# A change to a kernel

A Trainium2 kernel in raw Bass for eight cores. Each change is traced through the code before it is run; then its result is given, and at the end why.

## The inputs

From the reference program:

~~~python
D_MODEL = 1024
BATCH = 8
SEQ = 4096
DEPTH = 1
DA_HEADS = 4
DA_V_DIM = D_MODEL // (2 * DA_HEADS)
DA_HEAD_DIM = DA_V_DIM // 2
A_QK = DA_HEADS * 2 * DA_HEAD_DIM
A_V = DA_HEADS * DA_V_DIM
Q_BLOCK = 128
GLA_HEADS = 4
GLA_DV = D_MODEL // (2 * GLA_HEADS)
GLA_DK = GLA_DV // 2
B_QK = GLA_HEADS * GLA_DK
B_V = GLA_HEADS * GLA_DV
GLA_GATE_RANK = 16
GLA_TAU = 16.0
GLA_CHUNK = 64
RMS_EPS = 1e-6
SPLITS = (A_QK, A_QK, A_V, A_V,
          B_QK, B_QK, B_V, B_V, GLA_GATE_RANK,
          D_MODEL, D_MODEL)
D_IN = sum(SPLITS)
kernel_name = 'hybrid_diffattn_gla_gated_merge'
def setup_inputs(seed: int = 0) -> dict:
    key = jax.random.key(seed)
    ks = jax.random.split(key, 16)
    L = DEPTH
    nrm = jax.random.normal
    f32 = jnp.float32
    return {
        'x': nrm(ks[0], (BATCH, SEQ, D_MODEL), f32),
        'g_pre': 1.0 + 0.05 * nrm(ks[1], (L, D_MODEL), f32),
        'w_in': nrm(ks[2], (L, D_MODEL, D_IN), f32) * D_MODEL ** -0.5,
        'lam_q1': 0.1 * nrm(ks[3], (L, DA_HEAD_DIM), f32),
        'lam_k1': 0.1 * nrm(ks[4], (L, DA_HEAD_DIM), f32),
        'lam_q2': 0.1 * nrm(ks[5], (L, DA_HEAD_DIM), f32),
        'lam_k2': 0.1 * nrm(ks[6], (L, DA_HEAD_DIM), f32),
        'g_sub_a': 1.0 + 0.05 * nrm(ks[7], (L, DA_V_DIM), f32),
        'w_alpha': nrm(ks[8], (L, GLA_GATE_RANK, B_QK), f32) * GLA_GATE_RANK ** -0.5,
        'b_alpha': 0.1 * nrm(ks[9], (L, B_QK), f32),
        'g_sub_b': 1.0 + 0.05 * nrm(ks[10], (L, GLA_DV), f32),
        'w_up_a': nrm(ks[11], (L, A_V, D_MODEL), f32) * A_V ** -0.5,
        'w_up_b': nrm(ks[12], (L, B_V, D_MODEL), f32) * B_V ** -0.5,
        'w_out': nrm(ks[13], (L, D_MODEL, D_MODEL), f32) * D_MODEL ** -0.5,
        'g_post': 1.0 + 0.05 * nrm(ks[14], (L, D_MODEL), f32),
    }
~~~

## The kernel

This version passes the check below. Parts that the changes do not touch are left out, as marked.

~~~python
import math
from contextlib import ExitStack
import numpy as np
import ml_dtypes
import concourse.bass as bass
import concourse.mybir as mybir
from concourse.bass_utils import run_bass_kernel_spmd
F32 = mybir.dt.float32
BF16 = mybir.dt.bfloat16
AF = mybir.ActivationFunctionType
ALU = mybir.AluOpType
AX = mybir.AxisListType
S = 4096
D = 1024
T = 512
NT = S // T
DIN = 5648
EPS = 1e-6
LAM_INIT = 0.8 - 0.6 * math.exp(-0.3 * 0)
SLOPES = [2.0 ** (-8.0 * (h + 1) / 4) for h in range(4)]
C_QA, C_KA, C_VA, C_ZA, C_QB, C_VB, C_ZB, C_LR, C_GA, C_GB = 0, 512, 1024, 1536, 2048, 2560, 3072, 3584, 3600, 4624
W_QA, W_KA, W_VA, W_ZA, W_QK, W_VB, W_ZB, W_G, W_U, W_O = 0, 1, 2, 3, 4, 5, 6, 7, 11, 13
PLAIN_COL = {W_QA: C_QA, W_KA: C_KA, W_VA: C_VA, W_ZA: C_ZA, W_QK: C_QB, W_VB: C_VB, W_ZB: C_ZB}
NCHUNK = 15
EXP_SHIFT = 20.0
NORM_LIMIT = 134.0
TURN_X = lambda t: t >= 2
TURN_K = lambda t: t >= 1
TURN_B = lambda t: t >= 1
TURN_A = lambda t: 1 <= t < NT - 1
REACH = [int((104.0 + 2 * 137.0 / 8 + 127 * s) / (128 * s)) for s in SLOPES]
ENGS = ("pe", "act", "dve", "pool", "sp")
SEM_LAT = 0.15
class _Buf:
    __slots__ = ("pool", "seq", "i", "users", "left", "before")
    def __init__(self, pool, seq):
        self.pool = pool
        self.seq = seq
        self.i = None
        self.users = []
        self.left = 0
        self.before = ()
class _Op:
    __slots__ = ("eng", "alts", "fn", "deps", "bufs", "is_dma", "sem", "val", "needs_inc", "prio", "idx", "mode", "atom", "table",
                 "stream", "pre", "nleft", "succ", "start", "fin", "ready", "nbytes")
class _Prog:
    def __init__(self):
        self.ops = []
        self.last_writer = {}
        self.readers = {}
        self.stream = None
        self.work = {}
        self.early_key = None
        self.pools, self.fifo, self.made, self.given, self.base, self.limit = {}, {}, {}, {}, {}, {}
    def pool(self, name, n, fifo=True, early=0):
        self.pools[name] = [None] * (n + early)
        self.base[name] = n
        self.limit[name] = None
        self.fifo[name] = fifo
        self.made[name] = 0
        self.given[name] = 0
    def close(self, name):
        self.limit[name] = self.made[name]
    def at(self, *stream):
        self.stream = stream
    def buf(self, pool):
        self.made[pool] += 1
        return _Buf(pool, self.made[pool] - 1)
    def op(self, alts, fn, reads=(), writes=(), dma=None, nbytes=0, mode=None, atom=None, claim=(), after=(), table=None):
        o = _Op()
        o.alts, o.fn, o.eng = alts, fn, None
        o.is_dma, o.nbytes = dma is not None, nbytes
        o.sem, o.val, o.needs_inc = dma, 0, o.is_dma
        o.idx, o.mode, o.atom, o.table = len(self.ops), mode, atom, table
        o.stream = self.stream
        o.prio = self.work.get(o.stream, 0.0)
        if "pe" in alts:
            self.work[o.stream] = o.prio + alts["pe"][0]
        o.succ, o.start, o.fin, o.ready = [], 0.0, 0.0, 0.0
        deps = {}
        for k in reads:
            w = self.last_writer.get(k)
            if w is not None:
                deps[w.idx] = (w, 0)
        for k in writes:
            for r in self.readers.get(k, ()):
                deps.setdefault(r.idx, (r, 1))
            w = self.last_writer.get(k)
            if w is not None and deps.get(w.idx, (w, 9))[1] != 0:
                deps[w.idx] = (w, 2)
        deps.pop(o.idx, None)
        o.deps = list(deps.values())
        pre = {}
        for k in after:
            for r in self.readers.get(k, ()):
                pre[r.idx] = r
            w = self.last_writer.get(k)
            if w is not None:
                pre[w.idx] = w
        o.pre = [r for i, r in pre.items() if i not in deps]
        o.bufs = []
        if self.early_key is not None and any(
                isinstance(b, _Buf) and b.pool in ("w", "xa", "hb") for b in [k[0] if isinstance(k, tuple) else k for k in list(reads) + list(writes)]):
            self.readers.setdefault("vxdone", []).append(o)
            self.readers.setdefault("xrdone", []).append(o)
            self.readers.setdefault("ytdone", []).append(o)
        for k in list(reads) + list(writes) + list(claim):
            b = k[0] if isinstance(k, tuple) else k
            if isinstance(b, _Buf) and b not in o.bufs:
                o.bufs.append(b)
                b.users.append(o)
                b.left += 1
        for k in reads:
            self.readers.setdefault(k, []).append(o)
        for k in writes:
            self.last_writer[k] = o
            self.readers[k] = []
        self.ops.append(o)
        return o
    def schedule(self):
        ops = self.ops
        free = dict.fromkeys(ENGS, 0.0)
        avail = {e: [] for e in ENGS}
        pools = self.pools
        dma_free = 0.0
# ... lines 126 to 128 left out
        atoms = {}
        for o in ops:
            b, e = o.stream[:2]
            o.prio = b + (e - b) * o.prio / max(self.work.get(o.stream, 0.0), 0.01)
            o.nleft = len(o.deps) + len(o.pre)
            for d, _ in o.deps:
                d.succ.append(o)
            for d in o.pre:
                d.succ.append(o)
            if o.atom is not None:
                atoms[o.atom] = atoms.get(o.atom, 0) + 1
        for o in ops:
            if o.nleft == 0:
                for e in o.alts:
                    avail[e].append(o)
        order = []
        def place(pool):
            best, bt = None, 0.0
            late = self.limit[pool] is not None and self.given[pool] >= self.limit[pool]
            for i, b in enumerate(pools[pool][:self.base[pool]] if late else pools[pool]):
                if b is None:
                    return i, 0.0
                if b.left == 0:
                    t = max(u.fin for u in b.users) + SEM_LAT
                    if best is None or t < bt:
                        best, bt = i, t
            return best, bt
        while len(order) < len(ops):
            best = None
            placed = {}
            for e in ENGS:
                ef = free[e]
                for o in avail[e]:
                    if e == "pe" and lock is not None and o.atom != lock:
                        continue
                    st = o.ready if o.ready > ef else ef
                    if best is not None and st > best[0]:
                        continue
                    if len(o.alts) > 1 and any(max(o.ready, free[a]) + o.alts[a][0] < st + o.alts[e][0] for a in o.alts):
                        continue
                    ok = True
                    for b in o.bufs:
                        if b.i is None:
                            if self.fifo[b.pool] and b.seq != self.given[b.pool]:
                                ok = False
                                break
                            if b.pool not in placed:
                                placed[b.pool] = place(b.pool)
                            i, t = placed[b.pool]
                            if i is None:
                                ok = False
                                break
                            st = max(st, t)
                        else:
                            for u in b.before:
                                if u.fin + SEM_LAT > st:
                                    st = u.fin + SEM_LAT
                    if not ok:
                        continue
                    key = (st, o.prio, o.idx)
                    if best is None or key < best[:3]:
                        best = (st, o.prio, o.idx, o, e)
            if best is None: self.report(avail)
            assert best is not None, ("stuck", len(order), [(e, [x.idx for x in avail[e]][:5]) for e in ENGS])
            st, _, _, o, e = best
            for b in o.bufs:
                if b.i is None:
                    i, _t = place(b.pool)
                    old = pools[b.pool][i]
                    b.before = list(old.users) if old is not None else ()
                    b.i = i
                    pools[b.pool][i] = b
                    self.given[b.pool] += 1
                if b.before:
                    o.deps.extend((u, 1) for u in b.before)
                b.left -= 1
            for a in o.alts:
                avail[a].remove(o)
            occ, tail = o.alts[e]
            if e == "pe" and o.mode != pe_mode:
                st += 0.1
                pe_mode = o.mode
            if e == "act" and o.table is not None and o.table != table:
                st += 1.29
                table = o.table
            o.eng, o.start = e, st
            free[e] = st + occ
            if o.is_dma:
                dma_free = max(dma_free, free[e]) + o.nbytes / 300e3
                o.fin = dma_free + 1.8
            else:
                o.fin = free[e] + tail
            if e == "pe" and o.atom is not None:
                if lock is None:
                    lock, lock_left = o.atom, atoms[o.atom]
                lock_left -= 1
                if lock_left == 0:
                    lock = None
            order.append(o)
            for s in o.succ:
                s.nleft -= 1
                if s.nleft == 0:
                    r = 0.0
                    for d, _ in s.deps:
                        if d.eng == "pe" and "pe" in s.alts:
                            t = d.start
                        elif "pe" in s.alts:
                            t = d.fin + 0.11
                        else:
                            t = d.fin + SEM_LAT
                        r = max(r, t)
                    s.ready = r
                    for a in s.alts:
                        avail[a].append(s)
        self.ops = order
        self.span = max(o.fin for o in order)
    def report(self, avail):
        for nm, bs in self.pools.items():
            print(nm, [(b.seq, b.left, b.users[0].idx) if b else None for b in bs], "given", self.given[nm])
        for e in ENGS:
            for x in avail[e][:5]:
                print(e, x.idx, [(b.pool, b.seq, b.i) for b in x.bufs])
    def bodies(self, sem_of):
        ops = self.ops
        def waits(o, d, kind):
            if d.is_dma or d.eng != o.eng:
                return True
            return o.eng in ("act", "dve", "pool")
        for o in ops:
            for d, kind in o.deps:
                if not d.is_dma and waits(o, d, kind):
                    d.needs_inc = True
        cnt = dict.fromkeys(ENGS, 0)
        dcnt = {}
        for o in ops:
            if o.is_dma:
                name = o.sem()
                dcnt[name] = dcnt.get(name, 0) + 16
                o.sem, o.val = sem_of(name), dcnt[name]
            elif o.needs_inc:
                cnt[o.eng] += 1
                o.sem, o.val = sem_of(o.eng), cnt[o.eng]
        known = {e: {} for e in ENGS}
        at_issue = {}
        waits_of = {}
        for n, o in enumerate(ops):
            kn = known[o.eng]
            need = []
            for d in sorted((d for d, kind in o.deps if waits(o, d, kind)), key=lambda d: -at_issue[d.idx][0]):
                if kn.get(id(d.sem), 0) >= d.val:
                    continue
                need.append((d.sem, d.val))
                for k, v in at_issue[d.idx][1].items():
                    if kn.get(k, 0) < v:
                        kn[k] = v
                kn[id(d.sem)] = max(kn.get(id(d.sem), 0), d.val)
            waits_of[o.idx] = need
            at_issue[o.idx] = (n, dict(kn) if o.needs_inc else None)
        def make(eng_name):
            my_ops = [o for o in ops if o.eng == eng_name]
            def body(e):
                for o in my_ops:
                    need = {}
                    for sem, v in waits_of[o.idx]:
                        need[id(sem)] = (sem, max(v, need.get(id(sem), (None, 0))[1]))
                    for sem, v in need.values():
                        e.wait_ge(sem, v)
                    ins = o.fn(e)
                    if o.needs_inc and ins is not None:
                        ins.then_inc(o.sem, 16 if o.is_dma else 1)
            return body
        return {eng_name: make(eng_name) for eng_name in ENGS}
def _pe(n):
    return {"pe": (max(n / 2400.0 + 0.0025, 0.025), 0.17)}
def _dve(n, rate=1.0, scalars=0):
    return (0.068 + 0.06 * scalars + n / rate / 960.0, 0.095)
def _act(n, psum=False):
    return ((0.051 if psum else 0.093) + n / 1200.0, 0.115)
def _pool(n):
    return (0.25 + n / 350.0, 0.05)
def _build(ntiles=NT):
    nc = bass.Bass("TRN2", target_bir_lowering=False, dynamic_dma_scratch_size=1024)
    def din(name, shape, dt=F32):
        return nc.dram_tensor(name, shape, dt, kind="ExternalInput").ap()
# ... lines 313 to 324 left out
    out = nc.dram_tensor("out", [S, D], F32, kind="ExternalOutput").ap()
    wsc = nc.dram_tensor("wsc", [NCHUNK, 128, 4096], BF16).ap()
    with ExitStack() as es:
        def SB(name, shape, dt):
            return es.enter_context(nc.sbuf_tensor("sb_" + name, shape, dt))
        def PSM(name, shape, dt):
            return es.enter_context(nc.psum_tensor("ps_" + name, shape, dt))
        KT = SB("KT", [128, 4, S], BF16)
        V = SB("V", [128, 4 * NT, 4, 130], BF16)
        NW = 3
        NWX = 2
        vx = V[:, 2 * NT:4 * NT, :, :].rearrange("p g h c -> p (g h c)")
        wbuf = [SB(f"wbuf{i}", [128, 4096], BF16) for i in range(NW)] + [vx[:, i * 4096:(i + 1) * 4096] for i in range(NWX)]
        wlr = SB("wlr", [128, 8, 32], BF16)
        walpha = SB("walpha", [128, 256], BF16)
        xr = [SB(f"xr{i}", [128, 1024], F32) for i in range(2)]
        xa = [SB(f"xa{i}", [128, 1024], F32) for i in range(2)] + xr
        hT = [SB(f"hT{i}", [128, 8, T], BF16) for i in range(2)]
        QT = [SB(f"QT{i}", [128, 4, T], BF16) for i in range(2)]
# ... lines 344 to 350 left out
        NTMP = 5
# ... lines 352 to 365 left out
        NPT = 4
        PT = [SB(f"PT{i}", [128, 2, T], BF16) for i in range(NPT)]
        NO = 4
# ... lines 369 to 383 left out
        NST = 4
        statA, statF, statB, statE = ([SB(f"stat{c}{i}", [128, 12], F32) for i in range(NST)] for c in "AFBE")
        lamv = tmp[0][:, 0:256]
        lamt = tmp[0][:, 256:384]
        wlr_st = tmp[1][:, 0:128].rearrange("p (kc c) -> p kc c", kc=8)
        walpha_st = tmp[1][:, 128:384]
        NSTG = 8
        stg = [KT[:, i // 2, 2048 + (i % 2) * 1024:2048 + (i % 2 + 1) * 1024].bitcast(F32) for i in range(NSTG)]
        sqk = SB("sqk", [128, 2, T], BF16)
        block2 = SB("block2", [128, 2, 32], BF16)
        ones = SB("ones", [128, 128], BF16)
        norm = SB("norm", [128, NT + 2], F32)
        okay = SB("okay", [128, 1], BF16)
        flag = SB("flag", [128, 1], mybir.dt.int32)
        qk = PSM("qk", [128, 4, 512], F32)
        acc = [PSM(f"acc{i}", [128, 512], F32) for i in range(2)]
        NPG = 2
        pg = [PSM(f"pg{i}", [128, 512], F32) for i in range(NPG)]
        def program(tag, near):
            P = _Prog()
            for nm, n in (("pg", NPG), ("w", NW), ("xa", 2), ("xr", 2), ("hb", 2), ("tmp", NTMP), ("PT", NPT), ("oaf", NO), ("otmp", 2),
                          ("statA", NST), ("statF", NST), ("statB", NST), ("statE", NST), ("stg", NSTG), ("gatedB", 2)):
                P.pool(nm, n, nm not in ("pg", "tmp"), {"w": NWX, "xa": 2, "hb": 4}.get(nm, 0))
            sems = {}
            def sem_of(name):
                if name not in sems:
                    sems[name] = es.enter_context(nc.semaphore(f"s{tag}_{name}"))
                return sems[name]
            for nm in ENGS:
                sem_of(nm)
            for nm in (["cst0", "cst1", "cst2"] + [f"stg{i}" for i in range(NSTG)] + [f"wld{i}" for i in range(NW + NWX)] + [f"wst{i}" for i in range(NW + NWX)]
                       + [f"xa{i}" for i in range(4)] + [f"xr{i}" for i in range(2)] + [f"sxr{i}" for i in range(2)] + [f"sxa{i}" for i in range(2)] + ["ko0", "ko1"]
                       + [f"th{i}" for i in range(6)] + ["tk0", "tk1", "tb0", "tb1"] + [f"ta{i}" for i in range(4)]):
                sem_of(nm)
            def ptr(b):
                return pg[b.i][:, :].bitcast(BF16).rearrange("p (n c) -> p n c", c=128)
            def load(fn_out, src, sem, writes, nbytes, reads=()):
                return P.op({"sp": (0.38, 0.0)}, lambda e: e.dma_start(out=fn_out(), in_=src), reads=reads, writes=writes, dma=sem,
                            nbytes=nbytes)
            def copy(out_f, in_f, reads, writes, n, psum=True, bf_in=False, engs=("dve", "act")):
                alts = {}
                if "dve" in engs:
                    alts["dve"] = _dve(n, (2.0 if bf_in else 1.0) if psum else 2.0)
                if "act" in engs:
                    alts["act"] = _act(n, psum)
                if "pool" in engs:
                    alts["pool"] = _pool(n)
                def fn(e):
                    if e is nc.scalar:
                        return e.activation(out=out_f(), in_=in_f(), func=AF.Copy)
                    return e.tensor_copy(out=out_f(), in_=in_f())
                return P.op(alts, fn, reads=reads, writes=writes)
            def turn(out_f, in_f, reads, writes, sem, nbytes):
                return P.op({"sp": (0.6, 0.0)}, lambda e: e.dma_start_transpose(out=out_f(), in_=in_f()), reads=reads, writes=writes, dma=sem,
                            nbytes=2 * nbytes)
            def mm(out_f, lhsT, rhs, start, stop, n, reads, writes, mode="full", atom=None, claim=(), after=(), **kw):
                lf = lhsT if callable(lhsT) else (lambda: lhsT)
                rf = rhs if callable(rhs) else (lambda: rhs)
                return P.op(_pe(n), lambda e: e.matmul(out=out_f(), lhsT=lf(), rhs=rf(), start=start, stop=stop, **kw),
                            reads=reads, writes=writes, mode=mode, atom=atom, claim=claim, after=after)
            def transpose(out_f, in_f, reads, writes, after=()):
                return P.op(_pe(128), lambda e: e.transpose(out=out_f(), in_=in_f(), identity=ident[:]), reads=list(reads) + ["ident"],
                            writes=writes, mode="full", after=after)
            consts = ((ident[:], ident_d, "ident", 0), (smalls[:], smalls_d, "smalls", 0),
                      (eft[:], ef_d, "eft", 1), (lamv, lamv_d, "lamv", 1), (tri4[:], tri_d, "tri4", 1),
                      (rmask[:], rmask_d, "rmask", 1), *((walpha_st[32 * j:32 * j + 16, :], w_alpha, f"wast{j}", 1) for j in range(4)),
                      (wlr_st, w_in[:, C_LR:C_LR + 16].rearrange("(kc p) c -> p kc c", p=128), "wlrst", 1), (gpost[:], gpost_d, "gpost", 2))
            for n in range(3):
                P.at((-3, -0.95, -0.3)[n], 0)
                keys = []
                for dst, src, key, m in consts:
                    if m == n:
                        load(lambda dst=dst: dst, src, lambda n=n: f"cst{n}", [key], 60000)
                        keys.append(key)
                for k in keys:
                    P.last_writer[k] = P.ops[-1]
            P.at(-0.95, 0)
            setup = {"lamv": P.buf("tmp"), "w": P.buf("tmp")}
            b_lam, b_w = setup["lamv"], setup["w"]
            b_lam.i, b_w.i = 0, 1
            P.pools["tmp"][0], P.pools["tmp"][1] = b_lam, b_w
            def small(eng, n, fn, reads, writes):
                return P.op({eng: _pool(n) if eng == "pool" else (_act(n) if eng == "act" else _dve(n))}, fn, reads=reads, writes=writes)
            small("pool", 4, lambda e: e.memset(mhalf[:], -0.5), [], ["mhalf"])
            small("pool", 256, lambda e: e.memset(state[:], 0.0), [], ["state"])
            small("pool", 128, lambda e: e.memset(stbf[:], 0.0), [], ["stbf"])
            small("pool", 1024, lambda e: e.memset(qtT[:], 0.0), [], ["qtT0", "qtT1"])
            small("pool", 128, lambda e: e.memset(walpha[:], 0.0), [], ["wazero"])
            small("pool", 128, lambda e: e.memset(wlr[:], 0.0), [], ["wlzero"])
            if near:
                small("pool", 64, lambda e: e.memset(block2[:], 0.0), [], ["block2z"])
                for v in range(2):
# ... lines 476 to 479 left out
            def v_ef(half):
                for par in range(2):
                    vv = V[:, half * 2 * NT:(half + 1) * 2 * NT, :, 128].rearrange("p (g two) h -> p g two h", two=2)[:, :, par, :]
                    small("dve", 64, lambda e, vv=vv, par=par: e.tensor_copy(out=vv, in_=eft[:, par * 4:par * 4 + 4].unsqueeze(1).to_broadcast([128, NT, 4])),
                          ["eft"], [f"Vef{half}{par}"] + (["vxdone"] if half else []))
# ... lines 485 to 489 left out
            small("dve", 128, lambda e: e.reduce_sum(out=lams[:, 0:2], in_=lamt.rearrange("p (a b) -> p a b", a=2), axis=AX.X),
                  ["lamt0", "lamt1", b_lam], ["lams01"])
            small("act", 2, lambda e: e.activation(out=lams[:, 2:4], in_=lams[:, 0:2], func=AF.Exp), ["lams01"], ["lams23"])
            small("dve", 1, lambda e: e.tensor_tensor(out=lams[:, 4:5], in0=lams[:, 3:4], in1=lams[:, 2:3], op=ALU.subtract), ["lams23"], ["nlam0"])
            small("dve", 1, lambda e: e.tensor_scalar(out=lams[:, 5:6], in0=lams[:, 4:5], scalar1=-LAM_INIT, scalar2=None, op0=ALU.add),
# ... lines 495 to 504 left out
            small("dve", 128, lambda e: e.tensor_tensor(out=wlr[:, :, 0:16], in0=wlr_st, in1=smalls[:, 0:8].unsqueeze(2).to_broadcast([128, 8, 16]),
                                                        op=ALU.mult), ["wlrst", "smalls", "wlzero", b_w], ["wlr"])
            def fill(t):
                P.at(t, t + 1, "fill")
            converted = set()
            WB = [-0.2] * 3 + [0.5] * 4 + [1.5] * 8
            def piece(w, k, c, src, rearr, scale, skey):
                b = P.buf("stg")
                P.op({"sp": (0.38, 0.0)}, lambda e: e.dma_start(out=stg[b.i] if rearr is None else stg[b.i].rearrange("p (a c) -> p a c", a=rearr), in_=src),
                     writes=[b], dma=lambda: f"stg{b.i}", nbytes=262144, claim=[w])
                def fn(e):
                    dst = wbuf[w.i][:, k * 512:(k + 1) * 512]
                    if e is nc.scalar:
                        return e.activation(out=dst, in_=stg[b.i], func=AF.Copy, scale=scale)
                    return e.tensor_scalar(out=dst, in0=stg[b.i], scalar1=scale, scalar2=None, op0=ALU.mult)
                P.op({"dve": _dve(512, 2.0, 1), "act": (0.6, 0.115), "pool": (1.2, 0.05)}, fn, reads=[b, "stgdone"] + skey, writes=[(w, k)])
            def acquire(c):
                w = P.buf("w")
                if c in converted:
                    P.op({"sp": (0.38, 0.0)}, lambda e: e.dma_start(out=wbuf[w.i][:, :], in_=wsc[c]), reads=[f"wsc{c}"],
                         writes=[(w, k) for k in range(8)], dma=lambda: f"wld{w.i}", nbytes=1 << 20)
                    return w
                converted.add(c)
                for k in range(8):
                    if c in PLAIN_COL:
                        src = w_in[k * 128:(k + 1) * 128, PLAIN_COL[c]:PLAIN_COL[c] + 512]
                        piece(w, k, c, src, None, (scq if c == W_QA else smalls)[:, k:k + 1], ["scq" if c == W_QA else "smalls"])
                    elif c < W_U:
                        j = c - W_G
                        src = w_in[k * 128:(k + 1) * 128, C_GA:C_GA + 2048].rearrange("p (two c) -> p two c", two=2)[:, :, j * 256:(j + 1) * 256]
                        piece(w, k, c, src, 2, smalls[:, k:k + 1], ["smalls"])
                    elif c < W_O:
                        ab, kc, j = k // 4, k % 4, c - W_U
                        src = w_up[ab][kc * 128:(kc + 1) * 128, j * 512:(j + 1) * 512]
                        piece(w, k, c, src, None, scu[:, ab:ab + 1], [f"scu{ab}"])
                    else:
                        kc, hh = (c - W_O) * 4 + k // 2, k % 2
                        src = w_out[kc * 128:(kc + 1) * 128, hh * 512:(hh + 1) * 512]
                        piece(w, k, c, src, None, 0.5, [])
                keep, P.stream = P.stream, (WB[c], WB[c] + 1)
                P.op({"sp": (0.38, 0.0)}, lambda e: e.dma_start(out=wsc[c], in_=wbuf[w.i][:, :]), reads=[(w, k) for k in range(8)],
                     writes=[f"wsc{c}"], dma=lambda: f"wst{w.i}", nbytes=1 << 20)
                P.stream = keep
                return w
            def group(b, n, reads, lhs, rhs, count=512, claim=(), after=(), out_f=None, last=(), mode="full"):
                for kc in range(n):
                    mm(out_f or (lambda: pg[b.i][:, :]), lambda kc=kc: lhs(kc), lambda kc=kc: rhs(kc), kc == 0, kc == n - 1, count,
                       reads if kc in (0, n - 1) else [], [b] + (list(last) if kc == n - 1 else []), mode=mode, claim=claim if kc == 0 else (),
                       after=after if kc == 0 else ())
            def wk(w):
                return [(w, k) for k in range(8)]
            def fm(w, t, col, b, claim=(), after=(), last=()):
                group(b, 8, wk(w) + [f"hT{t % 2}_{s}" for s in range(4)], lambda kc: wbuf[w.i][:, kc * 512 + col:kc * 512 + col + 128],
                      lambda kc: hT[t % 2][:, kc, :], claim=claim, after=after, last=last)
            def tm(w, t, s, b, claim=(), after=()):
                group(b, 8, wk(w) + [f"hT{t % 2}_{s}"], lambda kc: hT[t % 2][:, kc, s * 128:(s + 1) * 128],
                      lambda kc: wbuf[w.i][:, kc * 512:(kc + 1) * 512], claim=claim, after=after)
            def stage_a(t):
                P.at(t - 0.6, t - 0.15, "a") if t > 1 else P.at((-2, -0.5)[t], (-1, -0.3)[t], "a")
                for s in range(4):
                    g = 4 * t + s
                    xb, h, st = P.buf("xa"), P.buf("hb"), P.buf("statA")
                    load(lambda xb=xb: xa[xb.i][:], x[g * 128:(g + 1) * 128, :], lambda xb=xb: f"xa{xb.i}", [xb], 524288,
                         reads=[f"gates{t - 2}"] if t >= 2 else [])
                    P.op({"act": (1.04, 0.02)}, lambda e, xb=xb, h=h, st=st: e.activation(out=hb[h.i][:, :], in_=xa[xb.i][:], func=AF.Square,
                                                                                               accum_out=statA[st.i][:, 0:1]),
                         reads=[xb], writes=[h, st])
                    P.op({"dve": _dve(1)}, lambda e, st=st: e.tensor_scalar(out=statA[st.i][:, 1:2], in0=statA[st.i][:, 0:1], scalar1=1.0 / D, scalar2=EPS,
                                                                           op0=ALU.mult, op1=ALU.add), reads=[st], writes=[(st, 1)])
                    P.op({"pool": (0.45, 0.1)}, lambda e, st=st: e.tensor_tensor(out=statA[st.i][:, 2:3], in0=statA[st.i][:, 1:2], in1=mhalf[:, 0:1], op=ALU.pow),
                         reads=[(st, 1), "mhalf"], writes=[(st, 2)])
                    P.op({"dve": _dve(1024, 2.0, 1)}, lambda e, xb=xb, h=h, st=st: e.tensor_scalar(out=hb[h.i][:, :], in0=xa[xb.i][:], scalar1=statA[st.i][:, 2:3],
                                                                                           scalar2=None, op0=ALU.mult),
                         reads=[xb, (st, 2)], writes=[h])
                    if TURN_X(t):
                        turn(lambda s=s: hT[t % 2][:, :, s * 128:(s + 1) * 128], lambda h=h: hb[h.i][:, :], [h], [f"hT{t % 2}_{s}"],
                             lambda h=h: f"th{h.i}", 262144)
                        continue
                    b = P.buf("pg")
                    for kc in range(8):
                        transpose(lambda kc=kc, b=b: ptr(b)[:, kc, :], lambda kc=kc, h=h: hb[h.i][:, kc * 128:(kc + 1) * 128], [h], [b],
                                  after=[f"hT{t % 2}_{s}"])
                    copy(lambda t=t, s=s: hT[t % 2][:, :, s * 128:(s + 1) * 128], lambda b=b: ptr(b), [b], [f"hT{t % 2}_{s}"], 1024, bf_in=True)
            def silu(w, t, s, dst, key):
                b, z = P.buf("pg"), P.buf("tmp")
                tm(w, t, s, b, claim=[z], after=[f"{key}{s}"])
                P.op({"act": _act(512, True)}, lambda e: e.activation(out=tmp[z.i][:], in_=pg[b.i][:], func=AF.Tanh, scale=0.5), table="tanh", reads=[b], writes=[z])
                P.op({"dve": _dve(512)}, lambda e: e.scalar_tensor_tensor(out=dst[:, s, :], in0=tmp[z.i][:], scalar=1.0, in1=pg[b.i][:], op0=ALU.add,
                                                                         op1=ALU.mult), reads=[b, z], writes=[f"{key}{s}"])
            def b_qa(w, t):
                for j in range(4):
                    b = P.buf("pg")
                    fm(w, t, j * 128, b, after=[f"QT{t % 2}_{j}"])
                    copy(lambda j=j: QT[t % 2][:, j, :], lambda b=b: pg[b.i][:], [b], [f"QT{t % 2}_{j}"], 512)
            def b_ka(w, t):
                for j in range(4):
                    b = P.buf("pg")
                    fm(w, t, j * 128, b)
                    copy(lambda j=j: KT[:, j, t * T:(t + 1) * T], lambda b=b: pg[b.i][:], [b], [f"KT{j}_{t}"] + (["stgdone"] if t == 4 else []), 512)
            def b_va(w, t):
                if t == 4:
                    v_ef(1)
                for s in range(4):
                    b = P.buf("pg")
                    tm(w, t, s, b)
                    g = 4 * t + s
                    P.op({"dve": _dve(512)}, lambda e, g=g, b=b: e.tensor_tensor(
                        out=V[:, g, :, 0:128], in0=pg[b.i][:].rearrange("p (h c) -> p h c", h=4),
                        in1=eft[:, (g % 2) * 4:(g % 2) * 4 + 4].unsqueeze(2).to_broadcast([128, 4, 128]), op=ALU.mult),
                        reads=[b, "eft", f"Vef{g // (2 * NT)}{g % 2}"], writes=[f"V{g}"])
# ... lines 615 to 645 left out
            def stage_batt(t, ws):
                for i, (c, f) in enumerate(((W_QA, b_qa), (W_KA, b_ka), (W_VA, b_va))):
                    if i == len(ws):
                        ws.append(acquire(c))
                    f(ws[i], t)
                if near:
                    keep = P.stream
                    norms(t)
                    if t == ntiles - 1:
                        decide(t)
                    P.stream = keep
            def stage_za(t):
                w = acquire(W_ZA)
                for s in range(4):
                    silu(w, t, s, szA, "szA")
# ... lines 661 to 723 left out
            def gb_home(t):
                if t == ntiles - 1 and ntiles > 1:
                    return QT[(t + 1) % 2], "gbL", [f"QT{(t + 1) % 2}_{h}" for h in range(4)]
                return gbT, "gbT", []
# ... lines 728 to 783 left out
            def stage_att(t):
                P.at(t, t + 1, "att")
                units = [(h, u) for u in range(2) for h in range(4)]
                def live(h, u, i, kbi, a):
                    d = 2 * (2 * t + u - i) + a - kbi
                    return d >= 0 and (not near or d <= REACH[h])
                def pieces(h, u, i):
                    got, off = [], 0
                    for kbi in sorted(range(2), key=lambda k: (-sum(live(h, u, i, k, a) for a in range(2)), k)):
                        av = [a for a in range(2) if live(h, u, i, kbi, a)]
                        if av:
                            got.append((kbi, av, off))
                            off += 128 * len(av)
                    return got, off
# ... lines 798 to 800 left out
                def qk_pair(p, half, atom, other=None):
                    h, u, i = p
                    U = 2 * t + u
# ... lines 804 to 824 left out
                        def tri(e):
                            v = PT[pt.i][:].rearrange("p m (b c) -> p m b c", c=128)[:, :, 0:4:2, :]
                            return e.affine_select(out=v, in_=v, pattern=[[0, 2], [0, 2], [1, 128]], compare_op=ALU.is_ge, fill=0.0, base=0,
                                                   channel_multiplier=-1)
                        P.op({"pool": (0.7, 0.05)}, tri, reads=[pt], writes=[pt])
                def pv_pair(p):
                    h, u, i = p
                    U = 2 * t + u
# ... lines 833 to 876 left out
            def tanh_home(t, j, ab):
                if t < ntiles - 1 or ntiles == 1 or j > 3:
                    z = P.buf("tmp")
                    return lambda: tmp[z.i][:], [z], [z]
                if j < 2:
                    if ab == 0:
                        ends[j] = P.buf("xa")
                    z = ends[j]
                    return lambda: xa[z.i][:, ab * 512:(ab + 1) * 512], [(z, ab)], [z]
                q = 2 * (j - 2) + ab
                v = hT[(t + 1) % 2][:, 2 * q:2 * q + 2, :].rearrange("p a b -> p (a b)").bitcast(F32)
                return lambda: v, [f"hX{q}"] + [f"hT{(t + 1) % 2}_{i}" for i in range(4)], []
            ends = {}
            tanhs = {}
            def gates(t, j, wg):
                for ab in range(2):
                    b = P.buf("pg")
                    ap, keys, claim = tanh_home(t, j, ab)
                    col = ab * 256 + (j % 2) * 128
                    fm(wg, t, col, b, claim=claim, last=[f"gates{t}"] if j == 7 and ab == 1 else [])
                    P.op({"act": _act(512, True)}, lambda e, b=b, ap=ap: e.activation(out=ap(), in_=pg[b.i][:], func=AF.Tanh, scale=0.5), table="tanh",
                         reads=[b], writes=keys)
                    tanhs[t, j, ab] = ap, keys[:1]
# ... lines 900 to 944 left out
            def stage_f(t):
# ... lines 946 to 954 left out
                for s in range(4):
# ... lines 956 to 958 left out
                    xt = lambda xb=xb, kind=kind: (xa if kind == "xa" else xr)[xb.i]
                    load(lambda xt=xt: xt()[:], x[g * 128:(g + 1) * 128, :], lambda xb=xb, kind=kind: f"{kind}{xb.i}", [xb] + (["xrdone"] if g == 0 else []),
                         524288, reads=[] if last else ["yT0"])
                    zs = []
                    for hh in range(2):
                        b, z = P.buf("pg"), P.buf("tmp")
                        zs.append(z)
                        group(b, 8, [f"yT{kc}" for kc in range(8)] + [wo[i][1][2 * k + hh] for i in range(2) for k in range(4)],
                              lambda kc, s=s: yT[:, kc, s * 128:(s + 1) * 128],
                              lambda kc, hh=hh: (wo[kc // 4][0]() if callable(wo[kc // 4][0]) else wo[kc // 4][0])[
                                  :, (kc % 4) * 1024 + hh * 512:(kc % 4) * 1024 + (hh + 1) * 512], claim=[z])
                        P.op({"act": (0.571, 0.02)}, lambda e, b=b, st=st, hh=hh: e.activation(out=junk[:, hh, :], in_=pg[b.i][:], func=AF.Square,
                                                                                                     accum_out=statF[st.i][:, hh:hh + 1]),
                             reads=[b], writes=[(st, hh), f"junk{hh}"])
# ... lines 973 to 984 left out
                    P.op({"sp": (0.38, 0.0)}, lambda e, xt=xt, g=g: e.dma_start(out=out[g * 128:(g + 1) * 128, :], in_=xt()[:]),
                         reads=[xb, (xb, 0), (xb, 1)], writes=[f"out{g}"], dma=lambda xb=xb, kind=kind: f"s{kind}{xb.i}", nbytes=524288)
            P.early_key = True
            stage_a(0)
            if ntiles > 1:
                stage_a(1)
            P.close("xa")
            P.close("hb")
            ws = []
# ... lines 994 to 1016 left out
                if t < ntiles:
                    stage_za(t)
                if t > 0:
                    stage_e(t - 1, 4 if t == ntiles == NT else 0)
                    stage_f(t - 1)
                if t < ntiles:
                    stage_glaproj(t)
                    stage_gla(t)
                    stage_att(t)
                if 1 <= t and t + 1 < ntiles:
                    stage_a(t + 1)
                    fill(t)
                    stage_batt(t + 1, [])
            P.op({"sp": (0.05, 0.0)}, lambda e: None, reads=[f"out{g}" for g in range(4 * ntiles)] + [f"wsc{c}" for c in range(NCHUNK)], writes=["end"])
            P.schedule()
            return P, P.bodies(sem_of)
        first, quick = program("n", True)
        rest, full = program("f", False)
        _build.span, _build.full_span = first.span, rest.span
        gate = es.enter_context(nc.semaphore("s_gate"))
        block = es.enter_context(nc.Block())
        def run(name):
            def body(e):
                quick[name](e)
                far = e.value_load(flag[0:1, 0:1])
                with e.If(far != 0):
                    e.drain()
                    e.sem_inc(gate, 1)
                    e.wait_ge(gate, len(ENGS))
                    full[name](e)
            return body
        for name, deco in (("pe", block.tensor), ("act", block.scalar), ("dve", block.vector), ("pool", block.gpsimd), ("sp", block.sync)):
            deco(run(name))
        _build.sbuf_left = nc.sbuf_bytes_remaining
    return nc
def _host_consts():
# ... lines 1053 to 1062 left out
    return {
        "ident": np.eye(128, dtype=np.float32).astype(bf),
        "tri4": np.tile(tri, (1, 4)).astype(bf),
# ... lines 1066 to 1068 left out
_CACHE = {}
def kernel(x, g_pre, w_in, lam_q1, lam_k1, lam_q2, lam_k2, g_sub_a, w_alpha, b_alpha, g_sub_b, w_up_a, w_up_b, w_out, g_post):
    f = np.float32
    x = np.asarray(x, f)
    if "nc" not in _CACHE:
        _CACHE["nc"] = _build()
    nc = _CACHE["nc"]
# ... lines 1076 to 1096 left out
~~~

## The check

Each version is built for the chip and then run in the instruction-level simulator with its race detector on. The run must end, and the outputs must be finite and agree with the reference within bounds. A version can fail by a data race, a semaphore race, a deadlock, NaN or inf, wrong values, a read of memory that it has not written, or a refusal by the build. The simulator fills memory that was never written with NaN and refuses most reads of bytes that still belong to an earlier tile. The race detector takes semaphore waits and drains, with what follows from them, as order. Queue order serves between TensorE's matmuls and transposes, except in the row-tile case below; on another engine it does not order a compute instruction's write after an earlier compute instruction's read, whatever the distance. It also counts as data races, when nothing orders them, two engines on one PSUM bank and 32-partition quadrant, reads included; two matmuls from different row tiles of one tiling mode into one bank and quadrant; and two Pool instructions in which different Q7 cores both read or both write the same 16 partitions, the cores being counted from each operand's start partition. A wait on an engine's compute instruction covers its earlier compute instructions. Most reads of SBUF or PSUM bytes last written under another tensor's name are refused, padding included.

## Change 1, to the kernel above

~~~diff
--- before.py
+++ after.py
@@ -24,6 +24,7 @@
 NCHUNK = 15
 EXP_SHIFT = 20.0
 NORM_LIMIT = 134.0
+ROUNDS = 4
 TURN_X = lambda t: t >= 2
 TURN_K = lambda t: t >= 1
 TURN_B = lambda t: t >= 1
@@ -31,6 +32,7 @@
 REACH = [int((104.0 + 2 * 137.0 / 8 + 127 * s) / (128 * s)) for s in SLOPES]
 ENGS = ("pe", "act", "dve", "pool", "sp")
 SEM_LAT = 0.15
+DMA_US = {1 << 20: 2.8, 1 << 19: 1.55, 1 << 18: 0.9}
 class _Buf:
     __slots__ = ("pool", "seq", "i", "users", "left", "before")
     def __init__(self, pool, seq):
@@ -42,9 +44,10 @@
         self.before = ()
 class _Op:
     __slots__ = ("eng", "alts", "fn", "deps", "bufs", "is_dma", "sem", "val", "needs_inc", "prio", "idx", "mode", "atom", "table",
-                 "stream", "pre", "nleft", "succ", "start", "fin", "ready", "nbytes")
+                 "stream", "pre", "nleft", "succ", "start", "fin", "ready", "nbytes", "due", "heirs")
 class _Prog:
-    def __init__(self):
+    def __init__(self, due=None):
+        self.due = due
         self.ops = []
         self.last_writer = {}
         self.readers = {}
@@ -76,7 +79,8 @@
         o.prio = self.work.get(o.stream, 0.0)
         if "pe" in alts:
             self.work[o.stream] = o.prio + alts["pe"][0]
-        o.succ, o.start, o.fin, o.ready = [], 0.0, 0.0, 0.0
+        o.succ, o.start, o.fin, o.ready, o.heirs = [], 0.0, 0.0, 0.0, []
+        o.due = None if self.due is None else self.due[o.idx]
         deps = {}
         for k in reads:
             w = self.last_writer.get(k)
@@ -185,9 +189,9 @@
                                     st = u.fin + SEM_LAT
                     if not ok:
                         continue
-                    key = (st, o.prio, o.idx)
+                    key = (st, o.prio if e == "pe" or o.due is None else o.due, o.idx)
                     if best is None or key < best[:3]:
-                        best = (st, o.prio, o.idx, o, e)
+                        best = (*key, o, e)
             if best is None: self.report(avail)
             assert best is not None, ("stuck", len(order), [(e, [x.idx for x in avail[e]][:5]) for e in ENGS])
             st, _, _, o, e = best
@@ -201,6 +205,8 @@
                     self.given[b.pool] += 1
                 if b.before:
                     o.deps.extend((u, 1) for u in b.before)
+                    for u in b.before:
+                        u.heirs.append(o)
                 b.left -= 1
             for a in o.alts:
                 avail[a].remove(o)
@@ -214,7 +220,7 @@
             o.eng, o.start = e, st
             free[e] = st + occ
             if o.is_dma:
-                dma_free = max(dma_free, free[e]) + o.nbytes / 300e3
+                dma_free = max(dma_free, free[e]) + DMA_US.get(o.nbytes, o.nbytes / 290e3)
                 o.fin = dma_free + 1.8
             else:
                 o.fin = free[e] + tail
@@ -242,6 +248,17 @@
                         avail[a].append(s)
         self.ops = order
         self.span = max(o.fin for o in order)
+    def needs(self):
+        due = {}
+        end = self.span
+        for o in reversed(self.ops):
+            d = end
+            for s in o.succ + o.heirs:
+                lag = 0.11 if "pe" in s.alts else SEM_LAT
+                d = min(d, (s.start if s.eng == "pe" else due[s.idx]) - lag)
+            occ, tail = o.alts[o.eng]
+            due[o.idx] = d - (o.fin - o.start)
+        return due
     def report(self, avail):
         for nm, bs in self.pools.items():
             print(nm, [(b.seq, b.left, b.users[0].idx) if b else None for b in bs], "given", self.given[nm])
@@ -399,8 +416,8 @@
         acc = [PSM(f"acc{i}", [128, 512], F32) for i in range(2)]
         NPG = 2
         pg = [PSM(f"pg{i}", [128, 512], F32) for i in range(NPG)]
-        def program(tag, near):
-            P = _Prog()
+        def program(tag, near, due=None, dry=False):
+            P = _Prog(due)
             for nm, n in (("pg", NPG), ("w", NW), ("xa", 2), ("xr", 2), ("hb", 2), ("tmp", NTMP), ("PT", NPT), ("oaf", NO), ("otmp", 2),
                           ("statA", NST), ("statF", NST), ("statB", NST), ("statE", NST), ("stg", NSTG), ("gatedB", 2)):
                 P.pool(nm, n, nm not in ("pg", "tmp"), {"w": NWX, "xa": 2, "hb": 4}.get(nm, 0))
@@ -409,12 +426,13 @@
                 if name not in sems:
                     sems[name] = es.enter_context(nc.semaphore(f"s{tag}_{name}"))
                 return sems[name]
-            for nm in ENGS:
-                sem_of(nm)
-            for nm in (["cst0", "cst1", "cst2"] + [f"stg{i}" for i in range(NSTG)] + [f"wld{i}" for i in range(NW + NWX)] + [f"wst{i}" for i in range(NW + NWX)]
-                       + [f"xa{i}" for i in range(4)] + [f"xr{i}" for i in range(2)] + [f"sxr{i}" for i in range(2)] + [f"sxa{i}" for i in range(2)] + ["ko0", "ko1"]
-                       + [f"th{i}" for i in range(6)] + ["tk0", "tk1", "tb0", "tb1"] + [f"ta{i}" for i in range(4)]):
-                sem_of(nm)
+            if not dry:
+                for nm in ENGS:
+                    sem_of(nm)
+                for nm in (["cst0", "cst1", "cst2"] + [f"stg{i}" for i in range(NSTG)] + [f"wld{i}" for i in range(NW + NWX)] + [f"wst{i}" for i in range(NW + NWX)]
+                           + [f"xa{i}" for i in range(4)] + [f"xr{i}" for i in range(2)] + [f"sxr{i}" for i in range(2)] + [f"sxa{i}" for i in range(2)] + ["ko0", "ko1"]
+                           + [f"th{i}" for i in range(6)] + ["tk0", "tk1", "tb0", "tb1"] + [f"ta{i}" for i in range(4)]):
+                    sem_of(nm)
             def ptr(b):
                 return pg[b.i][:, :].bitcast(BF16).rearrange("p (n c) -> p n c", c=128)
             def load(fn_out, src, sem, writes, nbytes, reads=()):
@@ -435,7 +453,7 @@
                 return P.op(alts, fn, reads=reads, writes=writes)
             def turn(out_f, in_f, reads, writes, sem, nbytes):
                 return P.op({"sp": (0.6, 0.0)}, lambda e: e.dma_start_transpose(out=out_f(), in_=in_f()), reads=reads, writes=writes, dma=sem,
-                            nbytes=2 * nbytes)
+                            nbytes=2 * nbytes - 1)
             def mm(out_f, lhsT, rhs, start, stop, n, reads, writes, mode="full", atom=None, claim=(), after=(), **kw):
                 lf = lhsT if callable(lhsT) else (lambda: lhsT)
                 rf = rhs if callable(rhs) else (lambda: rhs)
@@ -517,7 +535,7 @@
                     if e is nc.scalar:
                         return e.activation(out=dst, in_=stg[b.i], func=AF.Copy, scale=scale)
                     return e.tensor_scalar(out=dst, in0=stg[b.i], scalar1=scale, scalar2=None, op0=ALU.mult)
-                P.op({"dve": _dve(512, 2.0, 1), "act": (0.6, 0.115), "pool": (1.2, 0.05)}, fn, reads=[b, "stgdone"] + skey, writes=[(w, k)])
+                P.op({"dve": _dve(512, 2.0, 1), "act": (0.6, 0.115), "pool": (1.7, 0.05)}, fn, reads=[b, "stgdone"] + skey, writes=[(w, k)])
             def acquire(c):
                 w = P.buf("w")
                 if c in converted:
@@ -1029,8 +1047,14 @@
                     stage_batt(t + 1, [])
             P.op({"sp": (0.05, 0.0)}, lambda e: None, reads=[f"out{g}" for g in range(4 * ntiles)] + [f"wsc{c}" for c in range(NCHUNK)], writes=["end"])
             P.schedule()
-            return P, P.bodies(sem_of)
-        first, quick = program("n", True)
+            return P, None if dry else P.bodies(sem_of)
+        due, shortest = None, None
+        for _ in range(ROUNDS):
+            trial, _none = program("n", True, due, True)
+            if shortest is None or trial.span < shortest[0]:
+                shortest = trial.span, due
+            due = trial.needs()
+        first, quick = program("n", True, shortest[1])
         rest, full = program("f", False)
         _build.span, _build.full_span = first.span, rest.span
         gate = es.enter_context(nc.semaphore("s_gate"))
~~~

### Trace

Step 1. The hunks in order.
- Constants `ROUNDS = 4` and `DMA_US`: numbers for the build-time model.
- `_Op` gains slots `due` and `heirs`; `_Prog` takes `due`, a dict from op index to time.
- `op()`: sets `o.heirs = []` and `o.due = self.due[o.idx]`.
- `schedule()`: the tie key uses `o.due` in place of `o.prio` off PE, and `best = (*key, o, e)`.
- Slot hand-over: records `u.heirs.append(o)`.
- DMA cost: `DMA_US.get(...)`.
- New `needs()`: a backward pass giving `due`.
- `program(tag, near, due, dry)`: semaphores are made only if not dry.
- `turn`: `nbytes=2 * nbytes - 1`.
- `piece`: Pool cost 1.7.
- End: four dry trials, the shortest one's `due` used for program "n"; "f" keeps `due=None`. No buffer, bank or shape changes. Only the issue order and the engine choice can change.

Step 2. Does the key still unpack? `key` has three fields, so `best` is (st, second, idx, o, e), five fields. `key < best[:3]` and `st, _, _, o, e = best` match. Mixing `prio` on PE with microseconds elsewhere affects ties only, since `st` leads. Closed by `best = (*key, o, e)`.

Step 3. Is `due` complete, and are its lookups defined? `needs` walks `reversed(self.ops)`, where `self.ops = order`. Every `s` in `o.succ` is scheduled after `o`, since `nleft` must reach 0. Every heir is scheduled after the old users, since `place` returns a slot only with `b.left == 0`. So `due[s.idx]` exists whenever it is read. The index is `len(self.ops)` at creation, and each trial builds the same program in the same sequence, so `self.due[o.idx]` resolves. `occ, tail` are unused.

Step 4. Do dry trials leave state in the chip's program? `fn` is called only in `body`, which `bodies` makes, and dry skips it. `sem_of` is not called in the printed dry path. `converted`, `ends` and `tanhs` are created inside `program`. The fixed `tmp` slots go through `P.pools["tmp"][0]`, local to P. Parts of `stage_e`, `stage_gla`, `decide` and others are left out, and no guess is made about them.

Step 5. `nbytes=2 * nbytes - 1`: 524287 misses the key 1<<19 and falls to `/ 290e3`. `nbytes` reaches no descriptor. The Pool cost likewise only steers the choice; the converting op has the same operands and was already allowed on Pool. Both are model-only.

Step 6. What ordering was carried by the old key and not by `deps`? For ordinary keys, reads, writes and hand-overs become entries in `o.deps`, and `waits` returns True for every DMA dependency and for same-engine pairs on act, dve and pool. `wld{i}`, `stg{i}` and `xa{i}` use one semaphore per slot, and the next DMA on a slot depends on the slot's earlier users. Those follow any order. The constants are different:
`load(lambda dst=dst: dst, src, lambda n=n: f"cst{n}", [key], 60000)`
`for k in keys: P.last_writer[k] = P.ops[-1]`
Several DMAs share one semaphore, and all their keys are made to point at the last load of the group in program order.

Step 7. Values under the old key. Group 0 is ident then smalls. Both have stream (-3, 0) and no PE work, so `prio` is -3 for both, both have st candidates from 0 on sp, and `idx` breaks the tie: ident first. In `bodies`, `dcnt[name] + 16` is assigned in schedule order: ident 16, smalls 32. A reader of "ident" or "smalls" depends on the smalls load and waits `cst0 >= 32`, which is the full sum. Group 1 has eft, lamv, tri4, rmask, four walpha loads and wlrst: nine loads, the last one 144, again the full sum.

Step 8. Values under `due`. The ident load has no dependents: `last_writer["ident"]` was moved to the smalls load before any reader was made. Its `succ` is empty. It uses no `_Buf`, since the key is a string, so `heirs` is empty too. `needs` then leaves `d = end`, and its due is the span less its own duration: nearly the end of the program. The smalls load has the readers of both keys, so its due is early, set by the weight conversions (`reads=[b, "stgdone"] + skey`) and the first transposes. At st = 0 on sp both are available; (0, early due) beats (0, about span). Smalls goes first and gets value 16; ident comes later and gets 32.

Step 9. Can ident still be issued before smalls? Both are free of dependencies and on sp alone, so both have the same `st` at every pass. The second field decides, and it puts ident behind. In group 1, eft through walpha have empty `succ` the same way, and wlrst carries all the readers, so wlrst gets `cst1` value 16 and the other eight get 32 to 144.

Step 10. What do the readers wait for? A reader of "ident" has the dependency `d` = smalls load, with `d.val` = 16, so the wait is `cst0 >= 16` (directly or inherited through `known`). The ident DMA adds its own 16 to the same semaphore from the same queue, and nothing orders that after the wait. The Trainium skill's DMA page says that two DMAs in flight on one semaphore can fill each other's count, so that a wait passes before the intended transfer has landed; the DMAs are not ordered by their queue. The wait for 16 of an eventual 32 can be met by part of each. `cst1 >= 16` of 144 has the same shape with nine loads.

Step 11. What follows in the data? sp issues smalls, the x loads (four slots) and up to eight `stg` pieces ahead of ident, as their dues are early. The transposes read `ident[:]` with no wait covering ident's DMA. That is also an unordered read against a DMA write, perhaps of NaN bytes. The lamv load targets `tmp[0]` and is uncovered likewise. The wait on the shared semaphore comes before each such read.

Step 12. Is `due` certainly used in the real build? `shortest = trial.span, due` holds None only if the first trial is not beaten. The three later trials optimise non-PE ties by need, and the model sees no cost for late constants, so a shorter one is likely, though the spans cannot be formed from the page. If the first won, the old tie order would stand and the constants would be sound.

Step 13. Could the new order leave the greedy scheduler stuck? FIFO pools are still granted by `b.seq != self.given[b.pool]`; "pg" and "tmp" are not FIFO. With `stage_e`, `stage_gla` and `schedule` partly left out, no cycle can be shown, so this remains a secondary risk at build time.

Step 14. Weighing. The likely fault is the constant groups: the last load in program order no longer holds the group's full count. First met is the `cst0`/`cst1` wait at 16, which increments of different DMAs can meet; after it come the unordered read of ident and possible NaN. The forecast is a semaphore race, with a data race on the constants as the near alternative, and a pass only if the undirected first trial wins.

Verdict before the run: it fails with a semaphore race (chance of passing: 13 in 100).

### Result

The version read memory that it had not written, or went out of bounds.

~~~text
RuntimeError: Attempt to read data for sbuf tensor sb_ident (id: 60) accessed memory that's uninitialized
~~~

## Trying a fix

Steps 8 to 11 found this: the uninitialized `sb_ident` is `ident[:]`, whose load has an empty `succ`, a late `due` and no covering wait behind `cst0 >= 16`. The repair tried here keeps each group's last load last, so its count is the group's sum: 32, 144 or 16.

~~~diff
--- before.py
+++ after.py
@@ -436,7 +436,7 @@
             def ptr(b):
                 return pg[b.i][:, :].bitcast(BF16).rearrange("p (n c) -> p n c", c=128)
-            def load(fn_out, src, sem, writes, nbytes, reads=()):
+            def load(fn_out, src, sem, writes, nbytes, reads=(), after=()):
                 return P.op({"sp": (0.38, 0.0)}, lambda e: e.dma_start(out=fn_out(), in_=src), reads=reads, writes=writes, dma=sem,
-                            nbytes=nbytes)
+                            nbytes=nbytes, after=after)
             def copy(out_f, in_f, reads, writes, n, psum=True, bf_in=False, engs=("dve", "act")):
                 alts = {}
@@ -472,5 +472,5 @@
                 for dst, src, key, m in consts:
                     if m == n:
-                        load(lambda dst=dst: dst, src, lambda n=n: f"cst{n}", [key], 60000)
+                        load(lambda dst=dst: dst, src, lambda n=n: f"cst{n}", [key], 60000, after=keys)
                         keys.append(key)
                 for k in keys:
~~~

With `after=keys`, each constant load enters `pre` of the later ones. Smalls is scheduled after ident and wlrst after its eight companions, so readers wait for 32 and 144. `needs` follows `succ`, so the earlier loads also get early dues. `pre` adds no semaphore wait and no new semaphore, and the edges run forward only. The remaining risk is another ordering assumption in left-out lines, such as the `ko` or `ta` transfers, exposed by the new tie order. Chance of passing: 73 in 100.

The patched version passed the check.

The run confirms that putting each group's last load last cures the fault: readers wait for the group's sum again. The edges add no semaphore wait, though between the eight earlier loads of group 1 they order more than needed and give up their order by due. The hunks passed together; the worry over `ko` and `ta` was a guess at left-out lines. The patched version was not run on a chip.

## Why change 1 failed

One wait on a semaphore that several DMAs share stands for all of them only if its count is their sum. The rule comes from the code, `for k in keys: P.last_writer[k] = P.ops[-1]`, and from the Trainium skill's DMA page: only the full count shows that data landed. Before the change the loads of a group tied on `prio`, and `idx` kept them in program order. A chip could be harmed too, since no wait there covers ident's DMA either (not run).

The trace in hindsight. Steps 6 to 9 hold the true cause, and their counts are right. What misled is the ranking in steps 10, 11 and 14. Step 10 says that the wait "can be met by part of each", which needs both DMAs in flight together. Step 11 itself puts smalls, x loads and `stg` pieces ahead of ident, so smalls' own 16 can meet the wait while ident may not even be issued.

The read of unwritten bytes was then left as "perhaps of NaN bytes" and put after a semaphore race. It was assumed, unchecked, that the checker would object at the wait. `key = (st, o.prio if e == "pe" or o.due is None else o.due, o.idx)` with the late due shows ident yielding to every ready sp load with the same `st` and an earlier due, which makes the unwritten read the likely first fault.

Step 12's doubt was fair, as the spans cannot be formed from the page; the result fits a trial with `due` winning. The data race that step 14 names as the near alternative has the same root, and the patched version shows neither. Step 1's "Only the issue order and the engine choice can change" is too narrow: `place` chooses slots while the schedule is made, and `bodies` gives counts in schedule order, so slots and counts can change too.

To carry over. When a scheduler's tie-break changes, look for dependencies rewritten by hand to the last DMA of a group on one semaphore: check that it still gets the highest count, and whether the others, left without users of their own, now drift late enough to be read unwritten.
